# A change to a kernel

A Trainium2 kernel in raw Bass. Each change is traced through the code before it is run; then its result is given, and at the end why.

## The inputs

From the reference program:

~~~python
D_MODEL = 1024
BATCH = 1
SEQ = 256
DEPTH = 1
MEM_LEN = 256
DA_HEADS = 8
DA_DK = D_MODEL // (2 * DA_HEADS)
DA_DV = 2 * DA_DK
Q_BLOCK = 128
RET_HEADS = 4
RET_DV = D_MODEL // RET_HEADS
RET_DK = RET_DV // 2
RET_CHUNK = 128
MEM_HEADS = 4
MEM_DH = D_MODEL // MEM_HEADS
N_BRANCH = 3
BRANCH_W = D_MODEL
N_GROUPS = 4
EXPERTS_PER_GROUP = 4
N_EXPERTS = N_GROUPS * EXPERTS_PER_GROUP
EXPERT_TOPK = 2
D_FF_EXPERT = D_MODEL // 2
DEEPNORM_ALPHA = (2.0 * DEPTH) ** 0.25
DEEPNORM_BETA = (8.0 * DEPTH) ** -0.25
EPS = 1e-5
SPLIT_SIZES = (DA_HEADS * 2 * DA_DK, DA_HEADS * 2 * DA_DK, DA_HEADS * DA_DV,
               RET_HEADS * RET_DK, RET_HEADS * RET_DK, RET_HEADS * RET_DV, RET_HEADS * RET_DV,
               MEM_HEADS * MEM_DH, N_BRANCH * D_MODEL)
SPLIT_POINTS = tuple(int(v) for v in np.cumsum(SPLIT_SIZES)[:-1])
IN_WIDTH = int(sum(SPLIT_SIZES))
VALUE_SLOTS = (2, 5)
_first_inputs = first_inputs
_narrow_inputs = first_inputs
DEPTH_2 = 2
GRID_W = 64
def setup_inputs(seed=0):
    out = dict(first_inputs(seed))
    for name, value in second_inputs(seed + 1).items():
        if name != "x":
            out[name + "_2"] = value
    return out
def setup_inputs(seed=0):
    import zlib
    import numpy as np
    out = dict(_drawn_inputs(seed))
    spreads = {}
    factors = {'attn_bqkv_2': 8.0, 'attn_sink_2': 8.0}
    for name, (base, spread) in spreads.items():
        noise = np.random.default_rng([zlib.crc32(name.encode()), seed]).standard_normal(out[name].shape)
        drawn = base * np.exp(spread * noise) if base else spread * noise
        out[name] = __import__('jax').numpy.asarray(drawn.astype(out[name].dtype))
    for name, factor in factors.items():
        out[name] = (out[name] * factor).astype(out[name].dtype)
    return out
~~~

## The kernel

This version passes the check below. Parts that the changes do not touch are left out, as marked.

~~~python
from contextlib import ExitStack
import numpy as np
import concourse.bass as bass
from concourse import mybir
F32 = mybir.dt.float32
F32R = mybir.dt.float32r
I32 = mybir.dt.int32
ALU = mybir.AluOpType
ACT = mybir.ActivationFunctionType
AX = mybir.AxisListType
P = 128
BANK = 512
# ... lines 13 to 15 left out
SEQ = 256
NT = SEQ // P
D = 1024
# ... lines 19 to 21 left out
MASKED = 1e30
DA_HEADS, DA_DK, DA_DV = 8, 64, 128
RET_HEADS, RET_DK, RET_DV = 4, 128, 256
MEM_HEADS, MEM_DH = 4, 256
N_GROUPS, PER_GROUP, N_EXPERTS = 4, 4, 16
# ... lines 27 to 32 left out
N_HEADS, N_KV, HEAD_DIM, GROUP = 16, 4, 64, 4
WINDOW = 128
D_FF = 2816
F_CHUNK = 256
GRID_W, ROPE_BASE, AXIS_DIM = 64, 10000.0, 32
N_MOD = 9
# ... lines 39 to 45 stand in the diff
    decay = []
    for h in range(RET_HEADS):
        diagonal = np.where(qq >= k, np.exp((qq - k) * log_g[h]), 0.0)
        behind = np.exp((P + qq - k) * log_g[h])
        decay.append(np.stack([diagonal, behind], axis=1))
# ... lines 51 to 53 left out
    tok = np.arange(SEQ)
# ... lines 55 to 62 left out
    out = {"dist": dist, "decay": decay, "window": window, "rope": rope, "dft": dft,
           "ident": np.eye(P), "index": np.tile(np.arange(N_GROUPS), (P, 1)),
           "before": np.triu(np.ones((P, P)), 1), "count": np.tile(np.arange(P), (P, 1)),
           "r_fold": np.tile(np.eye(N_GROUPS + N_EXPERTS), (2, 1))}
# ... lines 67 to 78 left out
        self.raised, self.seen, self.prev, self.next, self.state, self.own = {}, {}, None, 0, {}, {}
        self.groups = None
    def wait_ge(self, *names):
        for name in names:
            if not name:
                continue
            if isinstance(name, list):
                self.wait_ge(*name)
                continue
            for sem, value in self.own.get(name, []) if name[0] == "own" else self.tally.value.get(name, []):
                if self.seen.get(sem, 0) < value:
                    self.seen[sem] = value
                    self.e.wait_ge(self.tally.sems.get(sem), value)
    def wait_prev(self):
        sem, value = self.prev
        if self.seen.get(sem, 0) < value:
            self.seen[sem] = value
            self.e.wait_ge(self.tally.sems.get(sem), value)
    def then_inc(self, ins, sem, *names):
        self.tally.used.add(sem)
        ins.then_inc(self.tally.sems.get(sem), 1)
        self.raised[sem] = self.raised.get(sem, 0) + 1
        self.prev = (sem, self.raised[sem])
        for name in names:
            (self.own if name[0] == "own" else self.tally.value)[name] = [self.prev]
# ... lines 104 to 115 left out
class Stage:
    def __init__(self, k, name):
        self.k, self.d, self.m, self.name = k, k.d, k.m, name
    def plan(self, s):
        return iter((None,))
# ... lines 121 to 135 left out
def columns(w, c0, n):
    return [column_pieces(w, c0 + c * BANK) for c in range(n // BANK)]
class Kernel:
# ... lines 139 to 142 left out
    def ps(self, b):
        return self.m["psum"][b]
    def tok(self, name):
        return self.m[name][:].rearrange("p (t n) -> p t n", t=NT)
    def feat(self, name, tokens=SEQ):
        return self.m[name][:].rearrange("p (k s) -> p k s", s=tokens)
# ... lines 149 to 151 left out
    def use_ring(self, banks):
        self.ring, self.ring_at = list(banks), 0
    def bank(self):
        while self.ring[self.ring_at % len(self.ring)] in self.held:
            self.ring_at += 1
        b = self.ring[self.ring_at % len(self.ring)]
        self.ring_at += 1
        self.held.add(b)
        return self.take_bank(b)
    def take_bank(self, b):
        self.bank_uses[b] += 1
        return b, self.bank_uses[b]
# ... lines 164 to 194 left out
        at = 2 + 3 * name[0] + name[1]
# ... lines 196 to 209 left out
class Lhs(Stage):
    def __init__(self, k, name, src, ready, dst, free=(), affine=None, affine_ready=(), scratch_free=()):
        super().__init__(k, name)
        self.src, self.ready, self.dst, self.free = src, ready, (k.m[dst + "_hi"], k.m[dst + "_lo"]), free
        self.affine, self.affine_ready, self.scratch_free = affine, affine_ready, scratch_free
    def plan(self, s):
        self.use = [self.k.bank() for _ in range(KD // 2)]
        self.k.drop(self.use)
        yield
# ... lines 219 to 233 left out
        ps = self.k.ps(self.use[j][0])
# ... lines 235 to 245 left out
        use = self.use[j]
        ps, (h, l) = self.k.ps(use[0]), self.parts(j)
# ... lines 248 to 253 left out
        scale, shift = self.affine
# ... lines 255 to 270 left out
    def dve_part(self, s, j):
        use = self.use[j]
        ps, (h, l) = self.k.ps(use[0]), self.parts(j)
        if self.affine is None:
            s.wait_ge((self.name, "hi", j), self.free)
            s.then_inc(s.e.tensor_tensor(l, ps[:], h.bitcast(F32), ALU.subtract), "dve_out", (self.name, "lo", j),
                       ("bank", *use))
            return
        if j % 2 == 0:
# ... lines 280 to 283 left out
            for i in range(2):
                kk, c = 2 * j + i, slice(i * SEQ, i * SEQ + SEQ)
                s.then_inc(s.e.tensor_scalar(self.m["ex"][:, 0, c], ps[:, c], scale[:, kk:kk + 1],
# ... lines 287 to 296 left out
    def plan(self, s):
        self.use = []
        for pair in self.pairs:
            self.use += [self.k.bank() for _ in pair]
            self.k.drop(self.use[-2:])
            yield
    def pe(self, s):
        for pair in self.pairs:
# ... lines 305 to 311 left out
        for pair in self.pairs:
# ... lines 313 to 316 left out
        for pair in self.pairs:
# ... lines 318 to 320 left out
class Rows(Stage):
# ... lines 322 to 326 left out
    def plan(self, s):
        self.n, self.use = [], []
        for c, (first, second) in enumerate(self.weights):
            self.use.append([self.k.bank() for _ in range(NT)])
            self.n.append([self.k.piece(first)])
            yield
            self.n[c].append(self.k.piece(second))
            self.k.drop(self.use[c])
            yield
    def done(self, c, t):
        return (self.name, "done", c, t)
    def pe(self, s):
        hi, lo = self.lhs.dst
        for c in range(len(self.weights)):
            for part, n in enumerate(self.n[c]):
                wh, wl = self.k.halves(n, KH)
                s.wait_ge(self.lhs.half(2 * part), self.lhs.half(2 * part + 1), ("hi", n), ("lo", n))
                for t in range(NT):
                    if part == 0:
                        s.wait_ge(self.k.empty(self.use[c][t]))
                    ps, tok = self.k.ps(self.use[c][t][0]), slice(t * P, t * P + P)
# ... lines 348 to 352 left out
                    if part or t == NT - 1:
                        s.then_inc(last, "pe_gemm", self.done(c, t), ("used", n))
# ... lines 355 to 367 left out
                    evac(s, c, t, self.k.ps(self.use[c][t][0]), self.done(c, t), ("bank", *self.use[c][t]))
            yield
        s.mark((self.name, "act" if split == self.k.split_hi else "dve"))
class Features(Stage):
# ... lines 372 to 376 left out
    def plan(self, s):
        self.n, self.use = [], []
        for c, (first, second) in enumerate(self.weights):
            self.use.append([self.k.bank() for _ in range(2)])
            self.n.append([self.k.piece(first)])
            yield
            self.n[c].append(self.k.piece(second))
            self.k.drop(self.use[c])
            yield
    def pe(self, s):
        hi, lo = self.lhs.dst
        for c in range(len(self.weights)):
# ... lines 389 to 392 left out
            for q in range(4):
# ... lines 394 to 401 left out
                if q % 2:
                    s.then_inc(last, "pe_gemm", (self.name, "done", c, q // 2), ("used", n0), ("used", n1))
# ... lines 404 to 411 left out
                self.evac(s, c, i, self.k.ps(use[0]), (self.name, "done", c, i), ("bank", *use))
            yield
        s.mark((self.name, "act"))
    def dve(self, s):
        for c in range(len(self.weights)):
            self.k.split_lo(s, self.n[c][0] + SPLIT_SLOTS)
            yield
            self.k.split_lo(s, self.n[c][0] + SPLIT_SLOTS)
            yield
class Heads(Stage):
    score_banks, halved = 1, False
    def __init__(self, k, name, units, free):
        super().__init__(k, name)
        self.units, self.free, self.n = units, free, len(units)
    def at(self, what, u):
        return (self.name, what, u)
    def plan(self, s):
        self.scores, self.turns, self.mixes = {}, {}, {}
        for i in range(-3, self.n + 1):
            if i + 3 < self.n:
                self.scores[i + 3] = [self.k.bank() for _ in range(self.score_banks)]
            if 0 <= i + 2 < self.n:
                self.k.drop(self.scores[i + 2])
            if 0 <= i < self.n:
                self.turns[i] = self.k.bank()
                self.k.drop([self.turns[i]])
            if 0 <= i - 1 < self.n:
                self.mixes[i - 1] = self.k.bank()
                self.k.drop([self.mixes[i - 1]])
            yield i
    def pe(self, s):
        s.wait_ge(("ld", "ident"))
        for i in range(-3, self.n + 1):
            if i + 3 < self.n:
                for use in self.scores[i + 3]:
                    s.wait_ge(self.k.empty(use))
                s.then_inc(self.score(s, i + 3), "pe_attn", self.at("scored", i + 3))
# ... lines 449 to 453 left out
                    last = s.e.transpose(self.k.ps(use[0])[:, cols], self.weights(i)[:, cols], self.m["ident"][:])
                s.then_inc(last, "pe_attn", self.at("turned", i))
            if 0 <= i - 1 < self.n:
                s.wait_ge(self.at("at", i - 1), self.k.empty(self.mixes[i - 1]))
# ... lines 458 to 460 left out
    def act(self, s):
        for i in range(-3, self.n + 1):
            if 0 <= i + 2 < self.n:
                self.soften_act(s, i + 2)
            if 0 <= i < self.n:
# ... lines 466 to 469 left out
                s.then_inc(s.e.activation(to, self.k.ps(use[0])[:, cols], ACT.Copy), "act_out", *names)
# ... lines 471 to 493 left out
class MemoryHeads(Heads):
    def __init__(self, k, name, q, keys, v, y, ready, free):
        super().__init__(k, name, [(h, t) for h in range(MEM_HEADS) for t in range(NT)], free)
        self.q, self.keys, self.v, self.y, self.ready = q, keys, v, y, ready
    def blocks(self, u):
        return 2
# ... lines 500 to 504 left out
        ps = self.k.ps(self.scores[u][0][0])[:, 0:SEQ]
# ... lines 506 to 509 left out
    def soften_dve(self, s, u):
        st, ps = self.m["st"][:, u % 4, :], self.k.ps(self.scores[u][0][0])[:, 0:SEQ]
        s.wait_ge(self.at("scored", u), self.at("written", u - 4))
        s.then_inc(s.e.tensor_reduce(st[:, 0:1], ps, AX.X, ALU.max, negate=True), "dve_out")
        s.wait_prev()
        s.then_inc(s.e.tensor_scalar(st[:, 1:2], st[:, 0:1], MEM_DH ** -0.5, None, ALU.mult), "dve_out",
                   self.at("bias", u))
    def soften_act(self, s, u):
        st, ps = self.m["st"][:, u % 4, :], self.k.ps(self.scores[u][0][0])[:, 0:SEQ]
        s.wait_ge(self.at("bias", u), self.at("turned", u - 4), self.free)
        s.then_inc(s.e.activation(self.weights(u), ps, ACT.Exp, bias=st[:, 1:2], scale=MEM_DH ** -0.5,
                                  accum_out=st[:, 2:3]), "act_out", self.at("weights", u), ("bank", *self.scores[u][0]))
    def weigh(self, s, u):
        st = self.m["st"][:, u % 4, :]
        s.wait_ge(self.at("weights", u))
        s.then_inc(s.e.reciprocal(st[:, 3:4], st[:, 2:3]), "dve_out", self.at("scale", u))
    def mix(self, s, u):
        h, _ = self.units[u]
# ... lines 528 to 532 left out
    def write_act(self, s, u):
        h, t = self.units[u]
        st, out = self.m["st"][:, u % 4, :], self.k.ps(self.mixes[u][0])[:, 0:MEM_DH]
        s.wait_ge(self.at("scale", u))
# ... lines 537 to 591 stand in the diff
    def mix(self, s, u):
        h, t = self.units[u]
        out = self.k.ps(self.mixes[u][0])[:, 0:DA_DV]
        for b in range(t + 1):
            last = s.e.matmul(out, self.m["at"][:, u % 2, b * P:b * P + P],
                              self.v[:, b, h * DA_DV:(h + 1) * DA_DV], start=(b == 0), stop=(b == t))
# ... lines 598 to 607 stand in the diff
        super().__init__(k, name)
        self.q, self.keys, self.v, self.ready, self.free, self.dst = q, keys, v, ready, free, q
        self.units = [(j, t) for j in range(N_HEADS // 2) for t in range(NT)]
        self.n = len(self.units)
# ... lines 612 to 614 left out
    def plan(self, s):
        self.scores, self.turns, self.mixes = {}, {}, {}
        for i in range(-2, self.n + 1):
            if i + 2 < self.n:
                self.scores[i + 2] = [self.k.take_bank(2 * (i % 2) + c) for c in range(2)]
            if 0 <= i < self.n:
                self.turns[i] = [self.k.take_bank(4 + c) for c in range(2)]
            if 0 <= i - 1 < self.n:
                self.mixes[i - 1] = self.k.take_bank(6 + i % 2)
        yield
    def soft(self, p, c):
        return self.m["work"][:, 2 * (p % 2) + c, :]
# ... lines 627 to 637 left out
                        last = s.e.transpose(self.k.ps(use[0])[:, cols], self.soft(i, c)[:, cols], self.m["ident"][:])
# ... lines 639 to 643 left out
    def score(self, s, p):
        j, t = self.units[p]
        for use in self.scores[p]:
            s.wait_ge(self.k.empty(use))
        for i, (x, w) in enumerate(((0, 0), (0, 1), (1, 0))):
            for c, use in enumerate(self.scores[p]):
                rows = slice(c * HEAD_DIM, (c + 1) * HEAD_DIM)
# ... lines 651 to 653 left out
        s.then_inc(last, "pe_attn", (self.name, "scored", p))
    def mix(self, s, p):
        j, t = self.units[p]
        g, use = 2 * j // GROUP, self.mixes[p]
# ... lines 658 to 665 left out
    def act(self, s):
        for i in range(-2, self.n + 1):
# ... lines 668 to 675 left out
            if 0 <= i - 1 < self.n:
                j, t = self.units[i - 1]
                s.wait_ge((self.name, "mixed", i - 1))
                for c in range(2):
                    rows = slice(c * HEAD_DIM, (c + 1) * HEAD_DIM)
                    s.then_inc(s.e.activation(self.dst[0][rows, j, t * P:t * P + P],
# ... lines 682 to 685 left out
    def exponents(self, s, p):
        st = self.m["st"][:, p % 4, :]
        s.wait_ge((self.name, "bias", p), *self.free)
        for c, use in enumerate(self.scores[p]):
            s.wait_ge((self.name, "turned", p - 2, c))
            s.then_inc(s.e.activation(self.soft(p, c), self.k.ps(use[0]), ACT.Exp, bias=st[:, 2 + c:3 + c],
                                      accum_out=st[:, 6 + c:7 + c]), "act_out", ("bank", *use))
        s.then_inc(s.e.activation(st[:, 8:10], st[:, 4:6], ACT.Exp), "act_out", (self.name, "exp", p))
    def dve(self, s):
        for i in range(-2, self.n + 1):
            if i + 2 < self.n:
                self.soften(s, i + 2)
            if 0 <= i + 1 < self.n:
                st = self.m["st"][:, (i + 1) % 4, :]
                s.wait_ge((self.name, "exp", i + 1))
                s.then_inc(s.e.tensor_tensor(st[:, 10:12], st[:, 6:8], st[:, 8:10], ALU.add), "dve_out")
                s.wait_prev()
                s.then_inc(s.e.reciprocal(st[:, 12:14], st[:, 10:12]), "dve_out", (self.name, "scale", i + 1))
# ... lines 704 to 711 left out
            if 0 <= i - 1 < self.n:
                (j, t), use = self.units[i - 1], self.mixes[i - 1]
                s.wait_ge((self.name, "out_hi", i - 1))
                for c in range(2):
                    rows, tok = slice(c * HEAD_DIM, (c + 1) * HEAD_DIM), slice(t * P, t * P + P)
                    s.then_inc(s.e.tensor_tensor(self.dst[1][rows, j, tok], self.k.ps(use[0])[rows, c * P:c * P + P],
# ... lines 718 to 721 left out
    def soften(self, s, p):
        j, t = self.units[p]
        st, first = self.m["st"][:, p % 4, :], self.scores[p][0][0]
        other, sinks = slice(P, 2 * P) if t == 0 else slice(0, P), self.m["sinks"]
        both = self.m["banks"][:, first:first + 2, :]
        s.wait_ge((self.name, "scored", p), ("ld", "tables"))
# ... lines 728 to 731 left out
        s.then_inc(s.e.tensor_reduce(st[:, 0:2], both, AX.X, ALU.max, negate=True), "dve_out")
        s.wait_prev()
        s.wait_ge("sinks")
        s.then_inc(s.e.tensor_tensor(st[:, 2:4], st[:, 0:2], sinks[:, 1, 2 * j:2 * j + 2], ALU.min), "dve_out")
        s.wait_prev()
        s.then_inc(s.e.tensor_tensor(st[:, 4:6], sinks[:, 0, 2 * j:2 * j + 2], st[:, 2:4], ALU.add), "dve_out",
                   (self.name, "bias", p))
    def pool(self, s):
        for p in range(self.n):
            st = self.m["st"][:, p % 4, :]
            s.wait_ge((self.name, "scale", p))
            for c in range(2):
                s.then_inc(s.e.tensor_scalar(self.soft(p, c), self.soft(p, c), st[:, 12 + c:13 + c], None, ALU.mult),
                           "pool_out", (self.name, "scaled", p, c))
        yield
class Gates(Rows):
    def __init__(self, k, name, lhs, n, dst, free, row, row_free):
        super().__init__(k, name, lhs, columns(k.d["w_in"][0], 7 * D + n * D, D), dve=self.add)
        self.which, self.dst, self.free, self.row, self.row_free = n, k.tok(dst), free, k.m[row], row_free
    def pool(self, s):
        s.wait_ge(*self.row_free)
        bias = self.d["b_gate"][0, self.which * D:(self.which + 1) * D]
        s.dma(self.row[:], bias.partition_broadcast(P), "ld_" + self.name, ("ld", self.name))
        yield from super().pool(s)
    def add(self, s, c, t, ps, done, bank):
        cols = slice(c * BANK, (c + 1) * BANK)
        s.wait_ge(done, ("ld", self.name), *self.free)
        s.then_inc(s.e.tensor_tensor(self.dst[:, t, cols], ps[:], self.row[:, cols], ALU.add), "dve_out", bank,
                   (self.name, "logits"))
# ... lines 761 to 763 left out
        self.gate, self.gates, self.first, self.free = k.tok(gate), gates, first, free
# ... lines 765 to 774 left out
            s.then_inc(s.e.tensor_tensor(merged[:, t, cols], ps[:], self.gate[:, t, cols], ALU.mult), "dve_out", bank,
                       ("merged", t, c), ("own", "merged", t, c))
# ... lines 777 to 779 left out
        s.then_inc(s.e.tensor_tensor(tmp, ps[:], self.gate[:, t, cols], ALU.mult), "dve_out", bank)
        s.wait_prev()
        s.wait_ge(("own", "merged", t, c))
        s.then_inc(s.e.tensor_tensor(merged[:, t, cols], merged[:, t, cols], tmp, ALU.add), "dve_out",
                   ("merged", t, c), ("own", "merged", t, c), ("own", "summed", t))
# ... lines 785 to 787 left out
        self.row_free, self.free = row_free, free
# ... lines 789 to 795 left out
        lam, tmp = self.m["lam"], self.m["sm"][:, 0, 0:2 * DA_DK].rearrange("p (a n) -> p a n", a=2)
        v = self.m["row_b"][:, 0:4 * DA_DK].rearrange("p (a b n) -> p a b n", a=2, b=2)
        s.wait_ge(("ld", "lambda"), *self.free)
        s.then_inc(s.e.tensor_tensor(tmp, v[:, :, 0, :], v[:, :, 1, :], ALU.mult), "dve_out", (self.name, "read"))
        s.wait_prev()
        s.then_inc(s.e.tensor_reduce(lam[:, 0:2], tmp, AX.X, ALU.add), "dve_out", (self.name, "sums"))
        s.wait_ge((self.name, "exp"))
        s.then_inc(s.e.tensor_tensor(lam[:, 4:5], lam[:, 3:4], lam[:, 2:3], ALU.subtract), "dve_out")
        s.wait_prev()
        s.then_inc(s.e.tensor_scalar(lam[:, 5:6], lam[:, 4:5], -LAMBDA_INIT, None, ALU.add), "dve_out", "lambda")
# ... lines 806 to 810 left out
        lam = self.m["lam"]
# ... lines 812 to 821 left out
        s.then_inc(s.e.tensor_scalar(ms, ms, 1.0 / DA_DV, EPS, ALU.mult, ALU.add), "dve_out", (self.name, "mean"))
# ... lines 823 to 841 left out
        self.qk, self.v, self.y, self.ready, self.v_ready, self.free = qk, v, y, ready, v_ready, free
    def plan(self, s):
        self.scores, self.mixes = [], []
        for h in range(RET_HEADS):
            self.scores.append(self.k.bank())
            self.k.drop([self.scores[h]])
            yield "scored"
            self.mixes.append(self.k.bank())
            self.k.drop([self.mixes[h]])
            yield "mixed"
    def pe(self, s):
        for h in range(RET_HEADS):
            ps, sm = self.k.ps(self.scores[h][0]), self.m["sm"][:, h % 2, :]
# ... lines 855 to 871 left out
            ps, sm = self.k.ps(self.scores[h][0]), self.m["sm"][:, h % 2, :]
            s.wait_ge((self.name, "scored", h), ("ld", "decay"), (self.name, "mixed", h - 2), *self.free)
            s.then_inc(s.e.tensor_tensor(sm[:, 0:2 * P], ps[:, 0:2 * P], decay[:, h, :], ALU.mult), "dve_out")
# ... lines 875 to 909 left out
        s.then_inc(s.e.tensor_scalar(rstd, var, EPS, None, ALU.add), "dve_out", (self.name, "var"))
# ... lines 911 to 925 left out
            s.then_inc(s.e.tensor_tensor(y[:, t, :], y[:, t, :], self.m["row_b"][:], ALU.add), "dve_out")
            s.wait_prev()
            s.then_inc(s.e.tensor_tensor(y[:, t, :], y[:, t, :], self.gate[:, t, :], ALU.mult), "dve_out",
                       (self.name, t))
# ... lines 930 to 938 left out
        self.k, self.m, self.name, self.x, self.before = k, k.m, name, x, before
# ... lines 940 to 983 left out
        self.x, self.norm, self.rows, self.after = x, norm, rows, after
# ... lines 985 to 989 left out
            s.then_inc(s.e.tensor_tensor(self.x[:, t, :], self.x[:, t, :], self.m["row_b"][:], ALU.add), "dve_out",
                       (self.name, t))
# ... lines 992 to 996 left out
        self.g, self.b, self.free = g, b, free
# ... lines 998 to 1019 left out
            s.then_inc(s.e.tensor_tensor(tmp, ps[:], self.gate[:, cols], ALU.mult), "dve_out", bank)
# ... lines 1021 to 1040 left out
        self.free, self.gain_free = free, gain_free
# ... lines 1042 to 1047 left out
    def plan(self, s):
        self.use = [self.k.bank() for _ in range(2)]
        self.k.drop(self.use)
        yield
    def pool(self, s):
        s.wait_ge(*self.free, *self.gain_free)
        for _, tile, _, parts, _ in self.tiles():
# ... lines 1055 to 1101 left out
    def plan(self, s):
        self.logits = self.k.bank()
        self.k.drop([self.logits])
        yield
        self.folded = self.k.bank()
        self.k.drop([self.folded])
        yield
# ... lines 1109 to 1229 left out
    def plan(self, s):
        self.ranks = self.k.bank()
        self.k.drop([self.ranks])
        yield
        self.turns = [self.k.bank() for _ in range(4)]
        self.k.drop(self.turns)
        yield
# ... lines 1237 to 1339 left out
    def plan(self, s):
        self.use = [self.k.bank() for _ in range(4)]
        self.k.drop(self.use)
        yield
# ... lines 1344 to 1385 left out
    def steps(self):
        yield "up", 0, 0
        yield "up", 0, 1
        for n in range(self.n):
            for part in range(2):
                yield ("up", n + 1, part) if n + 1 < self.n else ("bridge", n, part)
                if part == 0:
                    yield "turn", n, 0
                if n % PER_GROUP == 0 and n:
                    yield "spread", n // PER_GROUP - 1, part
                if n % PER_GROUP == 1 and part == 1:
                    yield "gather", n // PER_GROUP + 1, 0
                if n == self.n - 2 and part == 1:
                    yield "gather", N_TILES - 1, 0
            yield "down", n, 0
            if n == self.n - 1:
                yield "spread", n // PER_GROUP, 0
                yield "spread", n // PER_GROUP, 1
# ... lines 1404 to 1557 left out
    def steps(self):
        return 2 + 4 * len(self.chunks)
# ... lines 1560 to 1565 left out
    def plan(self, s):
        self.use = {}
        yield
        for n in range(len(self.chunks)):
            for q in range(4):
                if q == 0:
                    self.plan_sums(n - 2)
                yield
        self.plan_sums(len(self.chunks) - 2)
        self.plan_sums(len(self.chunks) - 1)
        yield
# ... lines 1577 to 1637 left out
    def columns(self, s, n):
        if n < 0 or self.summed(n)[1]:
            return
        j, half = self.chunks[n] // 2, self.chunks[n] % 2
        for v in self.summed(n)[0]:
            f = j * KD + half * 4
            s.wait_ge((self.name, "sum", n, v))
            s.then_inc(s.e.tensor_scalar(self.m["mod"][:, 2 * self.layer + v, f:f + 4],
                                         self.k.ps(self.use[n, v][0])[:, 0:4], 1.0 if j % 3 == 1 else 0.0, None,
                                         ALU.add), "dve_out", ("bank", *self.use[n, v]))
# ... lines 1648 to 1693 left out
class Pace:
    def __init__(self, work, total, ticks):
        self.work, self.total, self.ticks, self.at, self.done = work, total, ticks, 0, 0
    def tick(self):
        self.at += 1
        while self.done < self.total * self.at / self.ticks:
            self.done += 1
            next(self.work, None)
    def rest(self):
        for _ in self.work:
            pass
# ... lines 1705 to 1712 left out
    def steps(self):
        yield "up", 0, 0
        yield "early", 0, 0
        yield "up", 0, 1
        yield "second", 0, 0
        for i in range(self.n):
            if i + 1 < self.n:
                yield "up", i + 1, 0
            yield "tick", i, 0
            yield "turn", i, 0
            if i + 1 < self.n:
                yield "up", i + 1, 1
            yield "tick", i, 1
            if self.ending and i == self.n - 1:
                yield "ending", i, 0
            yield "down", i, 0
            yield "tick", i, 2
    def plan(self, s):
        self.k.use_ring(range(4, 8))
        self.acc = [self.k.take_bank(b) for b in range(4)]
        self.n_up, self.n_down, self.use, self.turns = {}, {}, {}, {}
        for what, i, part in self.steps():
            if what == "up":
                if part == 0:
                    self.use[i] = [self.k.bank() for _ in range(NT)]
                self.n_up[i, part] = self.k.piece(self.up(i)[part])
                if part:
                    self.k.drop(self.use[i])
            elif what == "turn":
                self.turns[i] = self.k.bank()
                self.k.drop([self.turns[i]])
            elif what == "down":
                self.n_down[i] = self.k.piece(self.down(i))
            else:
                yield what
        self.k.use_ring([4, 5, 6, 7, 0, 1, 2, 3])
        self.plan_tail()
# ... lines 1750 to 1996 left out
    def plan(self, s):
        self.use = [self.k.bank() for _ in range(N_KV // 2)]
        self.k.drop(self.use)
        yield
# ... lines 2001 to 2059 left out
class Fourier(Stage):
# ... lines 2061 to 2067 left out
    def plan(self, s):
        self.n = self.k.piece([(lambda x: x[:, 0:2 * BANK].rearrange("p (k n) -> p k n", k=2),
                                self.d["dft"].rearrange("(k p) n -> p k n", p=P))], 2 * BANK)
        self.first, self.second = [], []
        for _ in range(4 * NT):
            self.first.append(self.k.bank())
            self.k.drop(self.first[-1:])
        for _ in range(KD // 2):
            self.second.append(self.k.bank())
            self.k.drop(self.second[-1:])
        yield
    def pe(self, s):
# ... lines 2080 to 2082 left out
        for u, use in enumerate(self.first):
# ... lines 2084 to 2089 left out
            s.then_inc(last, "pe_gemm", (self.name, "first", u), (self.name, "first"))
# ... lines 2091 to 2105 left out
    def act(self, s):
        self.k.split_hi(s, self.n + SPLIT_SLOTS)
        for u, use in enumerate(self.first):
            g, t = u // NT, u % NT
            ps, ph = self.k.ps(use[0]), self.m["pq_hi"][:, t, g, :]
            s.wait_ge((self.name, "first", u), *self.free)
            s.then_inc(s.e.activation(ph[:, 0:SEQ], ps[:, 0:SEQ], ACT.Copy), "act_out")
            s.then_inc(s.e.activation(ph[:, SEQ:], ps[:, SEQ:], ACT.Copy, scale=-1.0), "act_out", (self.name, "cos", u))
        for f, use in enumerate(self.second):
            s.wait_ge((self.name, "second", f), (self.name, "first"))
            s.then_inc(s.e.activation(self.dst[0][:, 2 * f:2 * f + 2, :], self.k.ps(use[0])[:], ACT.Copy,
                                      scale=1.0 / SEQ), "act_out", (self.name, "hi", f))
        yield
    def dve(self, s):
# ... lines 2120 to 2128 left out
        for f, use in enumerate(self.second):
            h, l = self.dst[0][:, 2 * f:2 * f + 2, :], self.dst[1][:, 2 * f:2 * f + 2, :]
            s.wait_ge((self.name, "hi", f), (self.name, "first"))
# ... lines 2132 to 2191 left out
class Program:
    def __init__(self, k):
        self.k, d, m = k, k.d, k.m
        tok, feat = k.tok, k.feat
        w_in, w_kv, x = d["w_in"][0], d["w_mem_kv"][0], tok("x")
        self.begin = Begin(k, "begin")
        spare = m["spare"][:]
        def to_feat(name, dst, free=()):
            def evacuate(s, c, pair, ps, done, bank):
                f = 4 * c + 2 * pair
                s.wait_ge(done, *free)
                s.then_inc(s.e.activation(dst[:, f:f + 2, :], ps[:], ACT.Copy), "act_out", bank)
            return evacuate
        def to_tok(name, dst, free=(), func=ACT.Copy):
            def evacuate(s, c, t, ps, done, bank):
# ... lines 2207 to 2212 stand in the diff
        self.k_mem = Features(k, "k_mem", self.mem_t, columns(w_kv, 0, D), to_feat("k_mem", feat("b2")))
        self.q_mem = Features(k, "q_mem", self.x_t, columns(w_in, 6 * D, D),
                              to_feat("q_mem", feat("b0"), [("k_mem", "pe")]))
        self.mem = MemoryHeads(k, "mem", feat("b0"), feat("b2"), tok("b3"), tok("b4"),
                               [("q_mem", "act"), ("k_mem", "act"), ("v_mem", "act")], [("mem_t", "turned")])
        self.turn_rows = TurnRows(k, "turn_rows", [], [])
# ... lines 2219 to 2231 stand in the diff
        self.gate0 = Gates(k, "gate0", self.x_t, 0, "b4", [("yt2", "turned")], "row_c", [("mod0a", "dve")])
        self.da_norm = DifferentialNorm(k, "da_norm", tok("b3"), "da")
# ... lines 2234 to 2244 stand in the diff
        self.br1 = Branch(k, "br1", self.yt1, 1, "b4", "gate1", False, [("ret", "pe")])
        self.rows_ln1 = GainRows(k, "ln1", d["ln1_g"][0], d["ln1_b"][0], [("ret_norm", "dve")])
        self.router_weights = RouterWeights(k, "router_weights")
        self.merged_t = Lhs(k, "merged_t", tok("mg"), [[("merged", t, c) for c in range(2)] for t in range(NT)], "yt",
                            [("br1", "pe")])
        first = Residual(k, "res1", x, [("x_t", "turned")], ALPHA_1)
        self.w_o = ResidualRows(k, "w_o", self.merged_t, columns(d["w_o"][0], 0, D), first)
        self.load_context = LoadContext(k, "ctx")
        ctx, mg, b4 = tok("b3"), tok("mg"), tok("b4")
        self.ctx_t = Lhs(k, "ctx_t", ctx, [("ld", "ctx")] * 2, "xt", [("gate1", "pe")], k.mod(1, 0, 0), made_a, [])
        self.x1 = LhsByPairs(k, "x1", x, [first.norm.centred(t) for t in range(NT)], "xs",
                             [("br1", "dve"), ("ret_norm", "dve")], k.gb("ln1"), ["cols"], self.ctx_t.whole())
        self.gain1 = Gain(k, "gain1", x, first.norm, self.rows_ln1, [("x1", "turned")])
# ... lines 2258 to 2264 stand in the diff
                           centred(first.norm))
        self.ctx_ffn = self.conditioned("ctx_ffn", self.ctx_t, 0, 0, res_ctx, [("w_o", "pe")], True)
        self.router = Router(k, "router", self.x1, "router_weights")
        self.slots = Slots(k, "slots", "router", [("ret", "dve"), ("ret", "pe")])
# ... lines 2269 to 2398 left out
    def run(self, kind, s):
# ... lines 2400 to 2404 left out
        def steps(stage):
            return {"plan": stage.plan, "pe": stage.pe, "act": stage.act, "dve": stage.dve, "pool": stage.pool}[kind](s)
        def go(*stages):
            for stage in stages:
                for _ in steps(stage):
# ... lines 2410 to 2416 stand in the diff
            pace = Pace(work, total, 3 * stage.n - 3)
            for what in steps(stage):
                if what == "early":
                    go(*early)
                elif what == "ending":
                    pace.rest()
                    go(*ending)
                elif what == "tick":
# ... lines 2425 to 2457 stand in the diff
        go(self.yt1, self.br1)
        warm(ACT.Sqrt)
        go(self.rows_ln1, self.load_context, self.router_weights, self.merged_t, self.ctx_t, self.w_o)
        warm(ACT.Silu)
# ... lines 2462 to 2474 left out
        pace = Pace(routing(), self.mod0b.steps() + 6, 3 * self.ctx_ffn.n - 6)
# ... lines 2476 to 2494 left out
        pace = Pace(chain(self.mod0c), self.mod0c.steps(), 3 * self.last.n - 3)
# ... lines 2496 to 2642 left out
~~~

## The check

Each version is built for the chip and then run in the instruction-level simulator with its race detector on. The run must end, and the outputs must be finite and agree with the reference within bounds. A version can fail by a data race, a semaphore race, a deadlock, NaN or inf, wrong values, a read of memory that it has not written, or a refusal by the build. The simulator fills memory that was never written with NaN and refuses most reads of bytes that still belong to an earlier tile.

## Change 1, to the kernel above

~~~diff
--- before.py
+++ after.py
@@ -39,7 +39,7 @@
 def constants():
     q = np.arange(P, dtype=np.float64)[:, None]
     dist = (P + q) - np.arange(SEQ)[None, :]
-    dist = np.where(dist >= 0, dist, MASKED)
+    dist = np.where(dist >= 0, -dist, -MASKED)
     log_g = np.log(1.0 - 2.0 ** (-5.0 - np.arange(RET_HEADS)))
     k = np.arange(P)[:, None]
     qq = np.arange(P)[None, :]
@@ -537,55 +537,49 @@
         s.then_inc(s.e.activation(self.y[:, t, h * MEM_DH:(h + 1) * MEM_DH], out, ACT.Copy, scale=st[:, 3:4]),
                    "act_out", self.at("written", u), ("bank", *self.mixes[u]))
 class DifferentialHeads(Heads):
-    score_banks = 2
     def __init__(self, k, name, q, keys, v, y, ready, free):
         super().__init__(k, name, [(h, t) for h in range(DA_HEADS) for t in range(NT)], free)
         self.q, self.keys, self.v, self.y, self.ready = q, keys, v, y, ready
     def blocks(self, u):
         return self.units[u][1] + 1
+    def slope(self, u):
+        return 2.0 ** -(self.units[u][0] + 1.0)
     def soft(self, u):
         return self.m["work"][:, u % 4, :].rearrange("p (c n) -> p c n", c=2)[:, :, 0:self.blocks(u) * P]
+    def scored(self, u):
+        return self.k.ps(self.scores[u][0][0]).rearrange("p (c n) -> p c n", c=2)[:, :, 0:self.blocks(u) * P]
     def weights(self, u):
         return self.soft(u)[:, 0, :]
     def score(self, s, u):
         h, t = self.units[u]
         nk = self.blocks(u) * P
-        s.wait_ge(*self.ready)
+        s.wait_ge(*self.ready, ("ld", "tables"))
         for c in range(2):
-            rows = slice(c * DA_DK, (c + 1) * DA_DK)
-            last = s.e.matmul(self.k.ps(self.scores[u][c][0])[:, 0:nk], self.q[rows, h, t * P:t * P + P],
-                              self.keys[rows, h, 0:nk], start=True, stop=True)
+            rows, out = slice(c * DA_DK, (c + 1) * DA_DK), self.scored(u)[:, c, :]
+            s.e.matmul(out, self.q[rows, h, t * P:t * P + P], self.keys[rows, h, 0:nk], start=True, stop=False)
+            last = s.e.matmul(out, self.m["ident"][:], self.m["dist"][:, SEQ - nk:SEQ], start=False, stop=True)
         return last
     def soften_dve(self, s, u):
-        h, _ = self.units[u]
-        st, sm, nk, scale = self.m["st"][:, u % 4, :], self.soft(u), self.blocks(u) * P, DA_DK ** -0.5
-        s.wait_ge(("ld", "tables"), self.at("turned", u - 4), self.free)
-        for c in range(2):
-            s.wait_ge(self.at("scored", u))
-            s.then_inc(s.e.scalar_tensor_tensor(
-                out=sm[:, c, :], in0=self.m["dist"][:, SEQ - nk:SEQ], scalar=-(2.0 ** -(h + 1.0)) / scale,
-                in1=self.k.ps(self.scores[u][c][0])[:, 0:nk], op0=ALU.mult, op1=ALU.add), "dve_out",
-                ("bank", *self.scores[u][c]))
-        s.wait_prev()
-        s.wait_ge(self.at("written", u - 4))
-        s.then_inc(s.e.tensor_reduce(st[:, 0:2], sm, AX.X, ALU.max, negate=True), "dve_out")
-        s.wait_prev()
-        s.then_inc(s.e.tensor_scalar(st[:, 2:4], st[:, 0:2], scale, None, ALU.mult), "dve_out", self.at("bias", u))
+        st = self.m["st"][:, u % 4, :]
+        s.wait_ge(self.at("scored", u), self.at("written", u - 4))
+        s.then_inc(s.e.tensor_reduce(st[:, 0:2], self.scored(u), AX.X, ALU.max, negate=True), "dve_out")
+        s.wait_prev()
+        s.then_inc(s.e.tensor_scalar(st[:, 2:4], st[:, 0:2], self.slope(u), None, ALU.mult), "dve_out", self.at("bias", u))
     def soften_act(self, s, u):
         st, sm = self.m["st"][:, u % 4, :], self.soft(u)
-        s.wait_ge(self.at("bias", u))
+        s.wait_ge(self.at("bias", u), self.at("turned", u - 4), self.free)
         for c in range(2):
-            s.then_inc(s.e.activation(sm[:, c, :], sm[:, c, :], ACT.Exp, bias=st[:, 2 + c:3 + c], scale=DA_DK ** -0.5,
-                                      accum_out=st[:, 4 + c:5 + c]), "act_out", self.at("exp", u))
+            s.then_inc(s.e.activation(sm[:, c, :], self.scored(u)[:, c, :], ACT.Exp, bias=st[:, 2 + c:3 + c],
+                                      scale=self.slope(u), accum_out=st[:, 4 + c:5 + c]), "act_out", self.at("exp", u),
+                       ("bank", *self.scores[u][0]))
     def weigh(self, s, u):
         st, sm = self.m["st"][:, u % 4, :], self.soft(u)
         s.wait_ge(self.at("exp", u))
-        s.then_inc(s.e.reciprocal(st[:, 6:8], st[:, 4:6]), "dve_out")
+        s.then_inc(s.e.reciprocal(st[:, 6:8], st[:, 4:6]), "dve_out", self.at("scale", u))
         s.wait_prev()
         s.wait_ge("lambda")
-        s.then_inc(s.e.tensor_tensor(st[:, 8:9], st[:, 7:8], self.m["lam"][:, 5:6], ALU.mult), "dve_out")
-        s.wait_prev()
-        s.then_inc(s.e.tensor_scalar(sm[:, 0, :], sm[:, 0, :], st[:, 6:7], None, ALU.mult), "dve_out")
+        s.then_inc(s.e.tensor_scalar(st[:, 8:9], st[:, 7:8], self.m["lam"][:, 5:6], st[:, 4:5], ALU.mult, ALU.mult),
+                   "dve_out")
         s.wait_prev()
         s.then_inc(s.e.scalar_tensor_tensor(out=sm[:, 0, :], in0=sm[:, 1, :], scalar=st[:, 8:9], in1=sm[:, 0, :],
                                             op0=ALU.mult, op1=ALU.add), "dve_out", self.at("weights", u))
@@ -598,10 +592,12 @@
         return last
     def write_act(self, s, u):
         h, t = self.units[u]
-        out, i = self.k.ps(self.mixes[u][0])[:, 0:DA_DV], t * DA_HEADS + h
-        s.then_inc(s.e.activation(self.y[:, t, h * DA_DV:(h + 1) * DA_DV], out, ACT.Copy), "act_out")
+        st, out, i = self.m["st"][:, u % 4, :], self.k.ps(self.mixes[u][0])[:, 0:DA_DV], t * DA_HEADS + h
+        s.wait_ge(self.at("scale", u))
+        s.then_inc(s.e.activation(self.y[:, t, h * DA_DV:(h + 1) * DA_DV], out, ACT.Copy, scale=st[:, 6:7]), "act_out")
         s.wait_ge(("own", "squared"))
-        s.then_inc(s.e.activation(self.m["junk"][:], out, ACT.Square, accum_out=self.m["unit"][:, i:i + 1]),
+        s.then_inc(s.e.activation(self.m["junk"][:], out, ACT.Square, scale=st[:, 6:7],
+                                  accum_out=self.m["unit"][:, i:i + 1]),
                    "act_out", self.at("written", u), ("bank", *self.mixes[u]), ("own", "squared"))
 class WindowPairs(Stage):
     def __init__(self, k, name, q, keys, v, ready, free):
@@ -2207,6 +2203,14 @@
                 s.wait_ge(done, *free)
                 s.then_inc(s.e.activation(dst[:, t, c * BANK:(c + 1) * BANK], ps[:], func), "act_out", bank)
             return evacuate
+        def to_heads(name, dst, free):
+            def evacuate(s, c, pair, ps, done, bank):
+                s.wait_ge(done, *free)
+                for i in range(2):
+                    h = 4 * c + 2 * pair + i
+                    s.then_inc(s.e.activation(dst[:, h, :], ps[:, i * SEQ:i * SEQ + SEQ], ACT.Copy,
+                                              scale=2.0 ** (h + 1) * DA_DK ** -0.5), "act_out", bank)
+            return evacuate
         self.mem_t = Lhs(k, "mem_t", tok("b4"), [("ld", "mem")] * 2, "yt")
         self.v_mem = Rows(k, "v_mem", self.mem_t, columns(w_kv, D, D), act=to_tok("v_mem", tok("b3")))
         self.x_t = Lhs(k, "x_t", x, [("ld", "x")] * 2, "xt")
@@ -2219,13 +2223,13 @@
         self.mod0a = Modulation(k, "mod0a", 0, range(4), [spare], [m["decay"][:], m["row_g"][:]], [])
         self.load_decay = LoadDecay(k, "load_decay", [("mod0a", "pe")])
         made_a = [("mod0a", "dve"), ("mod0a", "act")]
-        self.gate2 = Gates(k, "gate2", self.x_t, 2, "b2", [("mem", "pe")], "row_b", [])
+        self.gate2 = Gates(k, "gate2", self.x_t, 2, "mg", [], "row_b", [])
         self.yt2 = Lhs(k, "yt2", tok("b4"), [("mem", "act")] * 2, "yt", [("mem", "pe")])
-        self.br2 = Branch(k, "br2", self.yt2, 2, "b2", "gate2", True, [])
+        self.br2 = Branch(k, "br2", self.yt2, 2, "mg", "gate2", True, [])
         self.lam = Lambda(k, "lam", [("gate2", "dve"), ("turn_rows", "turned", 1)], [("mem", "pe")])
-        self.q_da = Features(k, "q_da", self.x_t, columns(w_in, 0, D), to_feat("q_da", feat("b0"), [("br2", "pe")]))
+        self.q_da = Features(k, "q_da", self.x_t, columns(w_in, 0, D), to_heads("q_da", feat("b0"), [("br2", "pe")]))
         self.k_da = Features(k, "k_da", self.x_t, columns(w_in, D, D), to_feat("k_da", feat("b1"), [("br2", "pe")]))
-        self.v_da = Rows(k, "v_da", self.x_t, columns(w_in, 2 * D, D), act=to_tok("v_da", tok("b2"), [("br2", "dve")]))
+        self.v_da = Rows(k, "v_da", self.x_t, columns(w_in, 2 * D, D), act=to_tok("v_da", tok("b2"), [("mem", "pe")]))
         self.da = DifferentialHeads(k, "da", feat("b0"), feat("b1"), tok("b2"), tok("b3"),
                                     [("q_da", "act"), ("k_da", "act"), ("v_da", "act")],
                                     [("mem", "pe"), ("lam", "sums")])
@@ -2234,11 +2238,11 @@
         self.yt0 = Lhs(k, "yt0", tok("b3"), [("da_norm", 0), ("da_norm", 1)], "yt", [("da", "pe")])
         self.br0 = Branch(k, "br0", self.yt0, 0, "b4", "gate0", False, [("da", "pe")])
         self.qk = Features(k, "qk", self.x_t, columns(w_in, 3 * D, D), to_feat("qk", feat("b0"), [("br0", "pe")]))
-        self.v_ret = Rows(k, "v_ret", self.x_t, columns(w_in, 4 * D, D), act=to_tok("v_ret", tok("b1"), [("br0", "pe")]))
+        self.v_ret = Rows(k, "v_ret", self.x_t, columns(w_in, 4 * D, D), act=to_tok("v_ret", spare.rearrange("p (t n) -> p t n", t=NT), made_a))
         self.silu = Rows(k, "silu", self.x_t, columns(w_in, 5 * D, D),
                          act=to_tok("silu", tok("b2"), [("da", "pe")], ACT.Silu))
         self.gate1 = Gates(k, "gate1", self.x_t, 1, "b4", [("br0", "dve")], "row_c", [("gate0", "dve")])
-        self.ret = Retention(k, "ret", feat("b0"), tok("b1"), tok("b3"), [("qk", "act")], [("v_ret", "act")],
+        self.ret = Retention(k, "ret", feat("b0"), spare.rearrange("p (t n) -> p t n", t=NT), tok("b3"), [("qk", "act")], [("v_ret", "act")],
                              [("yt0", "turned"), ("br0", "dve")])
         self.ret_norm = RetentionNorm(k, "ret_norm", tok("b3"), "ret", tok("b2"), [("silu", "act")], [("lam", "read"), ("mod0a", "pe")])
         self.yt1 = Lhs(k, "yt1", tok("b3"), [("ret_norm", 0), ("ret_norm", 1)], "yt", [("ret", "pe")])
@@ -2258,7 +2262,7 @@
         self.rows_ln2 = GainRows(k, "ln2", d["ln2_g"][0], d["ln2_b"][0], [("gain1", "dve")])
         centred = lambda norm: norm.centred(0) + norm.centred(1)
         self.mod0b = Modulation(k, "mod0b", 0, range(4, 6), [m["b2"][:], m["b4"][:]], [spare],
-                                [("mod0a", "pe"), ("ret_norm", "dve"), ("br1", "dve"), ("merged_t", "turned"),
+                                [("mod0a", "pe"), ("ret", "pe"), ("ret_norm", "dve"), ("br1", "dve"), ("merged_t", "turned"),
                                  ("router", "logits")])
         made_b = made_a + [("mod0b", "dve"), ("mod0b", "act")]
         res_ctx = Residual(k, "res_ctx", ctx, [("ctx_t", "turned")], ALPHA_2, mg[:, 1, :], made_b, [("br1", "dve")],
@@ -2410,7 +2414,7 @@
                     pass
         def chain(*stages):
             for stage in stages:
-                yield from steps(stage)
+                yield from steps(stage) if isinstance(stage, Stage) else stage
         def warm(func):
             go(Warm(self.k, "warm", func))
         def paced(stage, work, total, early=(), ending=()):
@@ -2425,33 +2429,42 @@
                     pace.tick()
             pace.rest()
         go(self.begin, self.mem_t, self.v_mem, self.turn_rows, self.x_t)
-        pace = Pace(chain(self.mod0a), self.mod0a.steps(), 28)
+        pace = Pace(chain(self.mod0a), self.mod0a.steps(), 24)
         def beside(*stages):
             for _ in chain(*stages):
                 pace.tick()
+        def woven(stage, filler, every, most):
+            at = 0
+            for i, _ in enumerate(steps(stage)):
+                if i % every == every - 1 and at < most:
+                    next(filler, None)
+                    at += 1
         beside(self.k_mem, self.q_mem)
-        go(self.mem)
-        beside(self.gate2)
+        filler = steps(self.gate2)
+        woven(self.mem, filler, 3, 3)
         go(self.yt2)
+        for _ in filler:
+            pass
         beside(self.br2)
         go(self.lam)
         beside(self.q_da, self.k_da, self.v_da)
         pace.rest()
         go(self.load_decay)
-        filler = steps(self.gate0)
-        for i, _ in enumerate(steps(self.da)):
-            if i in (5, 10):
-                next(filler, None)
+        filler = chain(self.gate0, self.v_ret)
+        woven(self.da, filler, 2, 8)
         go(self.da_norm)
+        filler = chain(filler, self.silu)
+        for _ in range(2):
+            next(filler, None)
+        go(self.yt0)
         for _ in filler:
             pass
-        go(self.yt0, self.br0)
-        go(self.qk, self.v_ret)
-        filler = chain(self.silu, self.gate1)
+        go(self.br0)
+        go(self.qk)
+        filler = steps(self.gate1)
         for what in steps(self.ret):
             if what == "scored":
                 next(filler, None)
-        next(filler, None)
         go(self.ret_norm)
         for _ in filler:
             pass
~~~

### Trace

1. The diff, hunk by hunk.
- `constants()`: `dist` changes sign; masked entries become `-MASKED`.
- `DifferentialHeads`: one score bank per unit instead of two, halves at columns 0 and 256. The bias is added by a matmul of `ident` with `dist`. DVE only reduces; ACT reads PSUM and writes `work`. `weigh` is refactored.
- `write_act`: scale `st[:, 6:7]` on Copy and Square.
- `to_heads`: per-head scale in the q evacuation into `b0`.
- Buffers: gate2 and br2 move from `b2` to `mg`, the waits of `v_da` change, and `v_ret` moves from `b1` to `spare`.
- `mod0b` waits also for `("ret", "pe")`.
- `run`: `chain` accepts iterators, `woven` is new, the pace has 24 ticks, and the order of gate0, v_ret, silu and gate1 changes.

2. Algebra of the scores. `to_heads` stores q times 2^(h+1)/8, with h = 4c + 2·pair + i over c in 0..1, so 0..7. One 128-row feature block is one head, matching `self.q[rows, h, ...]`. PSUM gets 2^(h+1)·qk/8 − distance, because `ident.T @ dist` is `dist`. ACT multiplies by 2^-(h+1), which gives qk/8 − 2^-(h+1)·distance, the old exponent. For t=0, nk=128 and `dist[:, 128:256]` is −(q−k); for t=1 all 256 columns are used. DVE's `negate=True` maximum times the slope is the matching bias. The same values result.

3. Can −1e30 make NaN? The identity product adds 0·(−1e30), which is zero, and 1·(−1e30), which is finite. With h=7, ACT forms about −4e27 plus a bias, and Exp gives 0. The diagonal is unmasked, so each row sum is at least about 1 and the reciprocal is finite. Whether a left-out line of `constants()` also uses `dist` is not visible.

4. Does the second group in the bank damage the first? Order for c=0: matmul `start=True, stop=False`, then `ident` with `start=False, stop=True`; then the same for c=1. The Trainium skill's PSUM page states that a starting matmul clears the bits of the whole bank, not the data. Group 0 is already closed, so its columns 0..nk−1 stand. Columns 256..256+nk−1 are overwritten and then accumulated. Both groups fit in 512 fp32.

5. Row tiles: c=0 uses rows 0..63 and c=1 rows 64..127, now in one bank, and the same page forbids different row tiles in one bank at once. Between them stands the `ident` matmul over all 128 rows, which occupies both row groups. The two half-row matmuls are therefore never neighbours within a unit, and the next unit takes another bank. No conflict follows.

6. Operands. `self.m["ident"][:]` and `self.m["dist"]` are SBUF operands of 128 rows; PE waits for `("ld", "ident")` and now for `("ld", "tables")`. `k.ps(b)` is handed whole to `activation` in `WindowPairs.exponents`, so it serves as an access pattern, and `rearrange` gives [128, 2, 256]. The new `tensor_scalar` has two [P,1] scalars, one from `lam` and one from `st`, on SBUF. `scale=st[:, 3:4]` with Copy already has this form in `MemoryHeads`.

7. Waits removed from DVE's `soften_dve`: tables (now PE), `turned u-4` and `self.free` (now ACT in `soften_act`, which writes `work`). `wait_ge` recurses into the list `self.free`. DVE keeps `written u-4` before touching `st`. For u=0..3 that name has no value. Is mem's last ACT read of `st[:, 3:4]` still ordered before da's write of `st[:, 2:4]`? DVE waits `scored`, PE waited `("q_da", "act")`, and ACT evacuated q_da after all of mem. That chain orders it.

8. Score bank release. DVE reads, increments `bias`; ACT waits it and reads twice; the second activation's count is what `("bank", ...)` and `exp` finally name. PE's `empty` waits for that count, so PE's next write follows both readers. MemoryHeads has this chain too, and its links are printed.

9. `weigh`: st6 = 1/s0, st7 = 1/s1, and st8 = st7·lam5·s0. The mix is sm0 + st8·sm1; times st6 this gives sm0/s0 + lam5·sm1/s1. Square receives scale st6 as well, so `unit` holds the right sum. `wait_prev` stands after the reciprocal and after st8. ACT waits `scale`; slot reuse by u+4 waits `written u`.

10. `mg` and `b2`. gate2 writes logits into `mg`; br2 then writes `ps * gate` into the same columns, elementwise and in place. `b2` now holds mem keys until `("mem", "pe")`, which v_da waits for; silu still waits `("da", "pe")`. Whether a left-out stage uses `mg` before gate2 cannot be seen.

11. `spare`. mod0a uses it; v_ret waits `made_a`, without `("mod0a", "pe")`. Could PE still read it? `columns` on DVE waits `(self.name, "sum", n, v)` from PE, through the last chunk of mod0a, and `made_a` also names ACT. `pace.rest()` emits all of mod0a before the da loop. At the other end mod0b, which rewrites `spare`, waits `("ret", "pe")`, the reader of v. Its [128, 2, 1024] view needs 2048 columns; the declaration is left out, but mod0b pairs `spare` with whole tiles `b2` and `b4`.

12. `woven` by hand. mem has 12 trips; fills occur at 2, 5, 8, so three of gate2's four steps. Two banks stay held during yt2, which takes four: six of eight, leaving two. The rest of gate2 precedes br2. da has 20 trips; fills at 1, 3, ..., 15 are eight, exactly gate0's four and v_ret's four. After them no filler bank is held. The next fill finishes v_ret and starts silu, the second closes silu's first chunk, then yt0 takes four banks.

13. Deadlock in da: each trip takes score, turn and mix banks. With two held, six remain, so score u's bank returns at trip u−1. ACT releases it first thing in trip u−2, needing DVE's bias of that trip, scores from PE trip u−3 and `turned u-4`. All lie earlier. A score bank not yet released stays in `held` until the next trip. Filler pieces are numbered in the same order in every kind, since `run` is shared.

14. Ticks: k_mem, q_mem, br2, q_da, k_da and v_da give 6·4 = 24, the new total. `yield from A if ... else B` parses as one conditional. gate1's four steps fit the four `"scored"` yields, and the rest is drained after ret_norm.

15. Weighing. No fault was met on the printed lines. The riskiest new access is v_ret in `spare`: closed at the front by `made_a`, whose DVE part waits for PE's sums, and at the back by `("ret", "pe")` in mod0b. Residual doubt lies with hidden users of `mg`, `spare` and `dist`. The forecast is a pass; a race on a moved buffer would be the likeliest miss.

Verdict before the run: it passes the check (chance of passing: 80 in 100).

### Result

The version failed with a data race.

~~~text
PsumBankConflict: PSUM bank conflict (core 0): PE WRITE(bank) and the earlier PE WRITE(bank) both use PSUM bank 2, partitions 0-31, and nothing orders them: the earlier instruction is PE instruction #1283 and engine PE is only synchronized with PE instructions through #1282. PSUM collision: two Tensor Engine matmuls from different row tiles (stationary operands at SBUF partitions 0 and 64, tiling mode 64x128) write the same PSUM bank quadrant (partitions 0-127 and 0-127) without ordering. The PE array runs different row tiles of one tiling mode concurrently; on trn2 this is NRT error 1004 (PSUM_COLLISION) at 4 or more fp32 columns per matmul and silently wrong sums at 1-2 columns.
Prior Instruction I-9252 :  PE Matmult wait:S[ld_tables]>=112 out=[dt.float32@bank_set+1024:[[4096, 128], [1, 128]]] in=[dt.float32@b1_set:[[2048, 64], [1, 128]], dt.float32@b0_set:[[2048, 64], [1, 128]]] start_tensor_calc=True stop_tensor_calc=False tile_size=(64, 128) tile_position=(0, 0) 
Current Instruction I-9254 :  PE Matmult out=[dt.float32@bank_set+1280:[[4096, 128], [1, 128]]] in=[dt.float32@b1_set+131072:[[2048, 64], [1, 128]], dt.float32@b0_set+131072:[[2048, 64], [1, 128]]] start_tensor_calc=True stop_tensor_calc=False tile_size=(64, 128) tile_position=(64, 0) 
~~~

## Trying a fix

The message names two PE writes to bank 2: I-9252 at +1024, column 0, from rows 0..63, and I-9254 at +1280, column 256, from rows 64..127. Both are opening matmuls of `DifferentialHeads.score`, for c=0 and c=1, each with 128 columns, so t=0. PE #1283 is the earlier one, and PE is synchronized only through #1282. The change put both halves, formerly in separate banks, into `self.scores[u][0]`. Step 5 took the `ident` matmul between them for an ordering; issue order alone is none for different row tiles of one tiling mode that write the same PSUM bank quadrant. Before c=1 starts, a wait must cover the completed c=0 group. Raising `pe_attn` on c=0's `ident` matmul and waiting for it keeps the one score bank. `WindowPairs` gives its two halves separate score banks.

~~~diff
--- before.py
+++ after.py
@@ -557,4 +557,7 @@
         for c in range(2):
             rows, out = slice(c * DA_DK, (c + 1) * DA_DK), self.scored(u)[:, c, :]
+            if c:
+                s.then_inc(last, "pe_attn")
+                s.wait_prev()
             s.e.matmul(out, self.q[rows, h, t * P:t * P + P], self.keys[rows, h, 0:nk], start=True, stop=False)
             last = s.e.matmul(out, self.m["ident"][:], self.m["dist"][:, SEQ - nk:SEQ], start=False, stop=True)
~~~

The increment sits on the c=0 `ident` matmul, which follows I-9252, so the wait covers that write before I-9254 starts. PE waits only for its own earlier matmul, so no cycle arises. Sixteen units add sixteen `pe_attn` counts, and later named values follow through `raised`. Bank reuse is already guarded by `empty`. The remaining risk is a hidden second fault on the moved buffers `mg` and `spare`, whose other users are partly left out. Chance of passing: 82 in 100.

The patched version passed the check.

The pass confirms that a counted wait between the two halves removes the reported conflict, and no second fault showed; the patched version was not run on a chip. The wait cures the fault and keeps the one score bank. The message asks only that I-9252 be covered: "a wait must cover the completed c=0 group" asked for one matmul more, and separate banks, as before the change, would have needed no wait. It gives up any overlap of the c=1 opening matmul with the c=0 group. No other printed place needs the same mending. The moved buffers passed only together with the rest. The body of `empty`, on which step 8 and the try rest for the reuse of a bank, is left out; only its calls are printed.

## Why change 1 failed

The Trainium skill's PSUM page gives the rule: different row tiles may not access one bank at the same time, and software must synchronize them; disjoint columns do not help. Before the change, `score_banks = 2` and `self.scores[u][c][0]` kept the halves apart. For a chip, the page reports error 1004 for row tiles of one tiling mode; the failing version, which has a full-row matmul between them, was not run on one. In-order MATMULs do not rule a collision out.

The trace in hindsight. Step 5 went wrong. It found the very pair, then concluded "No conflict follows" from the fact that the two are never neighbours in the queue; the fact holds, the conclusion is false. No quoted line or rule makes a full-row matmul issued between two row tiles an ordering of them. In the failing version `score` has no wait or increment between its four matmuls; only the returned `last` is counted, in `Heads.pe`. Queue order was taken for the synchronization that the PSUM rule asks of software.

The hunk itself showed the change: `self.scores[u][c][0]`, one bank per half, became `self.scored(u)[:, c, :]`, one bank for both. Step 4 checked the accumulate bits and the 512-column fit of that sharing, which are separate questions from concurrent access. The trip counts of step 12 recount correctly: 12 for mem, 20 for da. Step 15 inherits the error: "No fault was met on the printed lines" is false, since `score` and `scored` are printed, and it named `spare` rather than the shared bank as the riskiest access.

To carry over. When a change packs matmuls whose operands start at different SBUF row groups into one PSUM bank, look for a semaphore wait between them; disjoint columns, or a full-row matmul issued in between, did not count as ordering here.
